# A change to a kernel

A Trainium2 kernel in raw Bass. Each change is traced through the code before it is run; then its result is given, and at the end why.

## The inputs

From the reference program:

~~~python
D_MODEL = 1024
BATCH = 1
SEQ = 256
DEPTH = 2
MIX_WIDTH = D_MODEL
HEAD_DIM = 64
ATTN_WIDTH = D_MODEL // 2
N_Q_HEADS = ATTN_WIDTH // HEAD_DIM
N_KV_HEADS = N_Q_HEADS // 4
KV_WIDTH = N_KV_HEADS * HEAD_DIM
WINDOW = 128
BLOCK = 128
ROPE_THETA = 500000.0
ROPE_DIM = HEAD_DIM // 4
CONV_WIDTH = D_MODEL // 4
CONV_K = 3
POOL_WIDTH = D_MODEL // 4
POOL_WINDOWS = (2, 4, 8, 16)
POOL_GROUP = POOL_WIDTH // len(POOL_WINDOWS)
IN_WIDTH = ATTN_WIDTH + 2 * KV_WIDTH + 3 * CONV_WIDTH + POOL_WIDTH
IN_SPLITS = (ATTN_WIDTH,
             ATTN_WIDTH + KV_WIDTH,
             ATTN_WIDTH + 2 * KV_WIDTH,
             ATTN_WIDTH + 2 * KV_WIDTH + CONV_WIDTH,
             ATTN_WIDTH + 2 * KV_WIDTH + 2 * CONV_WIDTH,
             ATTN_WIDTH + 2 * KV_WIDTH + 3 * CONV_WIDTH)
PEER_HEADS = 8
PEER_NKEYS = 128
PEER_EXPERTS = PEER_NKEYS * PEER_NKEYS
PEER_QDIM = 256
PEER_TOPK = 16
PEER_CHUNK = 128
EPS = 1e-6
MASK_VALUE = -1e30
RMS_EPS = 1e-6
Q_BLOCK = 128
def setup_inputs(seed=0):
    out = dict(first_inputs(seed))
    for name, value in second_inputs(seed + 1).items():
        if name != "x":
            out[name + "_2"] = value
    return out
def setup_inputs(seed=0):
    import zlib
    import numpy as np
    out = dict(_drawn_inputs(seed))
    spreads = {}
    factors = {'norm1_g': 3.192,
     'norm2_g': 20.043,
     'q_norm_g': 8.0,
     'k_norm_g': 8.0,
     'attn_sink': 8.0,
     'mla_q_norm_2': 5.907,
     'mla_kv_norm_2': 2.963,
     'pool_scale': 2.942,
     'rel_bias_2': 3.349,
     'norm_mix_post_2': 6.021,
     'norm_mlp_pre_2': 5.667,
     'norm_mlp_post_2': 6.268,
     'diff_lambda_2': 6.849,
     'diff_subln_2': 8.0}
    for name, (base, spread) in spreads.items():
        noise = np.random.default_rng([zlib.crc32(name.encode()), seed]).standard_normal(out[name].shape)
        drawn = base * np.exp(spread * noise) if base else spread * noise
        out[name] = __import__('jax').numpy.asarray(drawn.astype(out[name].dtype))
    for name, factor in factors.items():
        out[name] = (out[name] * factor).astype(out[name].dtype)
    return out
~~~

## The kernel

This version passes the check below. Parts that the changes do not touch are left out, as marked.

~~~python
from contextlib import ExitStack
import numpy as np
import concourse.bass as bass
from concourse import mybir
F32 = mybir.dt.float32
F32R = mybir.dt.float32r
I32 = mybir.dt.int32
U32 = mybir.dt.uint32
ALU = mybir.AluOpType
ACT = mybir.ActivationFunctionType
X = mybir.AxisListType.X
P = 128
D = 1024
S = 256
T = S // P
KD = D // P
DEPTH = 2
# ... lines 18 to 23 left out
NKEYS = 128
PLACES = 2
HALVES = ((0, 0), (0, 1), (1, 0))
# ... lines 27 to 29 left out
DH, MH, LH = 4, 4, 8
NOPE, ROPE2, VD = 64, 32, 64
LQ = NOPE + ROPE2
# ... lines 33 to 35 left out
BW = 512
# ... lines 37 to 41 left out
ARENA = 39424
N_CONSTS = 7
ROUND_MAGIC = 1.5 * 2 ** 23
class Ring:
    def __init__(self, full, free, uses, per_full=1):
        self.full, self.free, self.per_full = full, free, per_full
        self.at, self.per, self.base = {}, {}, {}
# ... lines 49 to 55 left out
    def buf(self, block, name):
        return self.at[block, name][0]
    def count(self, block, l, name):
        return self.base[block] + l * self.per[block] + self.at[block, name][1] + 1
    def free_at(self, block, l, name):
        return self.free[self.buf(block, name)], self.count(block, l, name)
    def full_at(self, block, l, name, more=0):
        return self.full[self.buf(block, name)], (self.count(block, l, name) + more) * self.per_full
    def emptied_at(self, block, l, name):
        return self.free[self.buf(block, name)], self.count(block, l, name) + 1
    def full_sem(self, block, name):
        return self.full[self.buf(block, name)]
    def free_sem(self, block, name):
        return self.free[self.buf(block, name)]
class Signal:
    def __init__(self, sem, a=0, b=0, step=1, primed=0):
        self.sem, self.step, self.primed = sem, step, primed
        self.per = {"a": a, "b": b}
        self.base = {"a": 0, "b": DEPTH * a}
    def at(self, block, l, k):
        return self.sem, (self.base[block] + l * self.per[block] + k) * self.step + self.primed
    def two_before(self, block, l, k):
        return self.sem, self.base[block] + l * self.per[block] + k
class Region:
    def __init__(self, tensor, start=0):
        self.t, self.at = tensor, start
    def take(self, *shape):
        n = int(np.prod(shape))
        v = self.t[:, self.at:self.at + n]
        self.at += n
        if len(shape) == 2:
            v = v.rearrange("p (a b) -> p a b", a=shape[0])
        elif len(shape) == 3:
            v = v.rearrange("p (a b c) -> p a b c", a=shape[0], b=shape[1])
        elif len(shape) == 4:
            v = v.rearrange("p (a b c d) -> p a b c d", a=shape[0], b=shape[1], c=shape[2])
        return v
def spread(ap, axis, n):
    v = ap.unsqueeze(axis)
    shape = list(v.shape)
    shape[axis] = n
    return v.broadcast_to(shape)
# ... lines 98 to 104 stand in the diff
ACCS = {
    "a": [f"ada{i}" for i in range(12)] + [f"in{i}" for i in range(4)] + ["pool0", "pool1"]
         + [f"sc{i}" for i in range(4)] + ["out0", "out1", "wq0", "s0", "wq1", "s1", "wq2", "s2", "wq3", "s3"],
# ... lines 108 to 112 left out
TURNS = {
    "a": [f"h1_{i}" for i in range(4)] + ["keys", "q0", "q1", "k"] + [f"pv{g}" for g in range(4)]
         + ["mix0", "mix1"] + [f"h2_{i}" for i in range(4)] + ["pairs0", "pairs1"],
    "b": [f"h_{i}" for i in range(4)] + [f"pv{g}" for g in range(4)] + ["cq", "ckv", "pv4", "pv5"]
         + [f"qm{i}" for i in range(4)] + [f"km{i}" for i in range(4)] + [f"pv{g}" for g in range(6, 10)]
# ... lines 118 to 127 stand in the diff
    for _name in SLABS[_block]:
# ... lines 129 to 132 left out
    "b": [f"pt{g}_{i}" for g in range(10) for i in range(2)],
# ... lines 134 to 140 stand in the diff
    with ctx:
        def sem(name):
            return ctx.enter_context(nc.semaphore(name))
        def sb(name, shape, dt=F32):
            return ctx.enter_context(nc.sbuf_tensor(name, shape, dt))
        acc = ctx.enter_context(nc.psum_tensor("acc", [P, 2, 4, S], F32))
        prob_ps = ctx.enter_context(nc.psum_tensor("prob_ps", [P, 2, 512], F32))
        turn_ps = ctx.enter_context(nc.psum_tensor("turn_ps", [P, 2, 512], F32))
        y_ps = acc[:].rearrange("p b (n x) s -> p b n (x s)", n=2)
        slabs = Ring([sem("slab_full0"), sem("slab_full1")], [None, None], SLABS, per_full=32)
        accs = Ring([sem("acc_full0"), sem("acc_full1")], [sem("acc_free0"), sem("acc_free1")], ACCS)
        turns = Ring([sem("turn_full0"), sem("turn_full1")], [sem("turn_free0"), sem("turn_free1")], TURNS)
# ... lines 153 to 158 left out
        v_hi = Signal(sem("v_hi"), a=NKEYS)
        v_lo = Signal(sem("v_lo"), a=NKEYS)
        c_exp = sem("c_exp")
# ... lines 162 to 168 stand in the diff
        rstd_ready = Signal(sem("rstd_ready"), a=3, b=6)
# ... lines 170 to 180 left out
        gated_rows = Signal(sem("gated_rows"), a=S // TOKG)
# ... lines 182 to 188 stand in the diff
        gelu_done = Signal(sem("gelu_done"), a=NKEYS)
        wt_ready = Signal(sem("wt_ready"), a=NKEYS)
        v_used = Signal(sem("v_used"), a=NKEYS)
        u_in = [Signal(sem(f"u_in{q}"), a=NKEYS // PLACES, step=16) for q in range(PLACES)]
        v_in = [Signal(sem(f"v_in{q}"), a=NKEYS // PLACES, step=16) for q in range(PLACES)]
# ... lines 194 to 211 left out
        passed = {e: sem(f"passed_{e}") for e in ("sp", "pe", "dve", "pool")}
        x = sb("x", [P, T, D])
        ident = sb("ident", [P, P])
        iota = sb("iota", [P, P])
        small = sb("small", [P, 1024])
        with ExitStack() as first:
            arena, slab, hT = (first.enter_context(nc.sbuf_tensor(n, shape, F32)) for n, shape in
                               (("arena", [P, ARENA]), ("slab", [P, 2, 4096]), ("hT", [P, KD, S])))
        with ExitStack() as second:
            def half(name, shape, dt=F32R):
                return second.enter_context(nc.sbuf_tensor(name, shape, dt))
# ... lines 223 to 228 left out
        expert_u = slab[:, 0, 0:2 * D].rearrange("p (q d) -> p q d", q=PLACES)
# ... lines 230 to 304 left out
        rd = Region(arena)
        bn = rd.take(T, D)
        wpre, wpost, wmpre, wmpost = rd.take(D), rd.take(D), rd.take(D), rd.take(D)
# ... lines 308 to 312 left out
        qk_at = rd.at
# ... lines 314 to 316 left out
        dv, mv = rd.take(T, 512), rd.take(T, 512)
        cc = rd.take(T, 416)
        g_at = rd.at
        gates = rd.take(T, NB * D)
# ... lines 321 to 328 stand in the diff
        pTb = rd.take(2, 4, 2, P)
        relu_b = Region(arena, rd.at - 2048).take(2, 4, S)
# ... lines 331 to 333 left out
        cqT, ckvT = rd.take(2, S), rd.take(S)
        assert rd.at <= ARENA, rd.at
        with ExitStack() as third:
            def place(name, *shape, dt=F32R):
                return third.enter_context(nc.sbuf_tensor(name, [P, *shape], dt))
# ... lines 339 to 343 left out
            place("beside_relu", hi_at - uT_at - 2 * (FF // P) * S, dt=F32)
            w_hi2 = place("w_hi2", 2048)
# ... lines 346 to 351 stand in the diff
        flip = Region(arena, g_at).take(P)
        onehot = Region(arena, g_at + 128).take(512)
# ... lines 354 to 358 left out
        def acc_nat(b, n=512):
            return acc[:, b].rearrange("p (t x) s -> p t (x s)", t=2)[:, :, 0:n]
# ... lines 361 to 388 left out
        def slab_at(name, block):
            return slab[:, slabs.buf(block, name), :]
# ... lines 391 to 402 left out
            sp.sem_inc(passed["sp"], 1)
        def load_halves(sp, block, name, halves):
            for dst, src in halves:
                sp.dma_start(dst, src).then_inc(slabs.full_sem(block, name), 16)
        def packed(block, l, name, n=4096, k=None, width=512):
            src = io[f"pack_{block}"][l][:, PACK_AT[block][name]:PACK_AT[block][name] + n]
            dst = slab_at(name, block)
            if k is None:
                return [(dst[:, a:a + n // 2], src[:, a:a + n // 2]) for a in (0, n // 2)]
            dst = dst.rearrange("p (k n) -> p k n", n=512)[:, 0:k, 0:width]
            src = src.rearrange("p (k n) -> p k n", k=k)
            return [(dst[:, a:a + k // 2], src[:, a:a + k // 2]) for a in (0, k // 2)]
        def slabs_a(sp, l):
            for i, name in enumerate(SLABS["a"]):
                wait_slab_free(sp, "a", l, i)
                if name == "in3":
                    halves = packed("a", l, name, n=2048, k=KD, width=256)
# ... lines 420 to 426 stand in the diff
            for q in range(PLACES):
# ... lines 428 to 434 stand in the diff
                sp.wait_ge(*v_lo.at("a", l, i - 1))
                sp.sem_inc(passed["sp"], 1)
# ... lines 437 to 452 left out
        def mlp_high(u):
# ... lines 454 to 459 stand in the diff
                    sp.wait_ge(*mlp_half.at("b", l, MLP.index(name) - 1))
                    sp.sem_inc(passed["sp"], 1)
                else:
# ... lines 463 to 472 stand in the diff
                    s = MLP.index(name)
                    dst, src = slab_at(name, "b"), mlp_source(name, l)
                    sp.dma_start(dst[:, 0:2048], src(0)).then_inc(slabs.full_sem("b", name), 16)
                    if s >= 2:
                        wait_slab_free(sp, "b", l, i)
                    sp.dma_start(dst[:, 2048:4096], src(1)).then_inc(slabs.full_sem("b", name), 16)
# ... lines 479 to 482 left out
        def _(sp):
            sp.dma_start(x[:], io["x"][0].rearrange("(t p) d -> p t d", p=P)).then_inc(x_in, 16)
# ... lines 485 to 487 left out
                sp.sem_inc(passed["sp"], 1)
# ... lines 489 to 492 left out
                sp.sem_inc(passed["sp"], 1)
# ... lines 494 to 497 left out
        def _(pe):
# ... lines 499 to 507 left out
            def gemm_nat(block, l, use, name=None, a=0, n=512, lhs=None):
                name = name or use
                w = w8(block, name)
                pe.wait_ge(*slabs.full_at(block, l, name))
                pe.wait_ge(*accs.free_at(block, l, use))
                dst = acc_nat(accs.buf(block, use))
                matmul_nat(dst, hT if lhs is None else lhs, lambda k: w(k, a, n), n)\
                    .then_inc(accs.full_sem(block, use), 1)
# ... lines 516 to 519 left out
            def gemm_T(block, l, use):
                w = w8(block, use)
                pe.wait_ge(*slabs.full_at(block, l, use))
                pe.wait_ge(*accs.free_at(block, l, use))
# ... lines 524 to 529 stand in the diff
                for i, src in enumerate(blocks):
                    ins = pe.transpose(turn_ps[0:rows, b, i * P:i * P + P], src, ident[:])
                ins.then_inc(turns.full_sem(block, use), 1)
# ... lines 533 to 536 left out
            def wait_turned(block, l, *uses):
                for u in uses:
                    pe.wait_ge(*turns.emptied_at(block, l, u))
            def score(block, l, g):
                d = group(block, g)
                use = f"sc{g}"
                pe.wait_ge(*accs.free_at(block, l, use))
# ... lines 544 to 579 left out
            with pe.Fori(0, DEPTH) as l:
# ... lines 581 to 684 left out
                        ins.then_inc(gates_full.sem, 1)
# ... lines 686 to 701 stand in the diff
                    if not (isinstance(i, int) and i < 2):
# ... lines 703 to 707 left out
                    ins.then_inc(am_full.sem, 1)
                def combine(i, m, first=False, last=False):
# ... lines 710 to 718 left out
                        ins.then_inc(y_full.sem, 1)
# ... lines 720 to 739 stand in the diff
                combine(NKEYS - 2, 2)
                combine(NKEYS - 1, 3, last=True)
# ... lines 742 to 754 left out
            with pe.Fori(0, DEPTH) as l:
# ... lines 756 to 789 stand in the diff
                turn("b", l, "ckv", [bt[:, t, 0:P] for t in range(T)])
# ... lines 791 to 821 stand in the diff
                         rows=LQ)
                pe.wait_ge(*qk_ready.at("b", l, 4))
                for i in range(4):
                    turn("b", l, f"km{i}", [kf[:, t, (2 * i + c) * LQ:(2 * i + c + 1) * LQ] for c in range(2) for t in range(T)],
# ... lines 826 to 840 stand in the diff
# ... lines 841 to 847 left out
                for c in range(NB):
                    wait_turned("b", l, f"bt{2 * c}", f"bt{2 * c + 1}")
                    pe.wait_ge(*slabs.full_at("b", l, f"br{c}"))
                    w = slab_at(f"br{c}", "b").rearrange("p (k n) -> p k n", k=4)
                    for n in range(GC):
                        use = f"br{c}_{n}"
                        pe.wait_ge(*accs.free_at("b", l, use))
# ... lines 855 to 902 left out
        def keep_turned(eng, block, l, use, dst, rows=P, n=512):
            eng.wait_ge(*turns.full_at(block, l, use))
            src = turn_ps[0:rows, turns.buf(block, use), 0:n]
            if len(dst.shape) == 3:
                src = src.rearrange("p (k s) -> p k s", k=dst.shape[1])
            copy(eng, dst, src).then_inc(turns.free_sem(block, use), 1)
        def copy(eng, dst, src):
            return eng.copy(dst, src) if eng is nc.scalar else eng.tensor_copy(dst, src)
# ... lines 911 to 916 left out
        def _(act):
            act = nc.scalar
            def load(sem, dst, src):
                act.dma_start(dst, src).then_inc(sem, 16)
            def wide(row, n):
                return row.unsqueeze(0).broadcast_to([P, n])
# ... lines 923 to 955 left out
            with act.Fori(0, DEPTH) as l:
# ... lines 957 to 1008 left out
                act.copy(hTr[:, 0], hT[:]).then_inc(htr_hi.sem, 1)
# ... lines 1010 to 1013 left out
                act.wait_ge(*turns.emptied_at("a", l, "pairs1"))
                with act.Fori(0, S // TOKG // STEP) as it:
                    for j in range(STEP):
                        n = it * STEP + j
# ... lines 1018 to 1026 stand in the diff
                        act.wait_ge(*wt_ready.at("a", l, i - 1))
                    act.activation(ga[:, m % 2, :], prob_ps[:, m % 2, 0:S], ACT.Gelu).then_inc(gelu_done.sem, 1)
                def v_high(i, m, place):
                    act.wait_ge(*v_in[m % 2].at("a", l, place + 1))
# ... lines 1031 to 1046 stand in the diff
                v_high(NKEYS - 1, 3, (NKEYS - 1) // 2)
# ... lines 1048 to 1059 left out
            act.wait_ge(t5_done, 8)
# ... lines 1061 to 1076 stand in the diff
                    use = f"g{i}"
# ... lines 1078 to 1124 stand in the diff
                for c in range(NB):
                    keep_turned(act, "b", l, f"bt{2 * c}", brT[:, 4 * c:4 * c + 2])
# ... lines 1127 to 1130 left out
                def slab_high(i):
                    act.wait_ge(*slabs.full_at("b", l, MLP[i]))
                    for u in (2 * i, 2 * i + 1):
                        if u >= 3:
                            before = MLP[(u - 3) // 2]
# ... lines 1136 to 1187 left out
        def _(dve_):
# ... lines 1189 to 1305 left out
            with dve.Fori(0, DEPTH) as l:
# ... lines 1307 to 1458 left out
                    dve.drain()
# ... lines 1460 to 1467 stand in the diff
                    g = ga[:, m % 2, :]
# ... lines 1469 to 1499 left out
            dve.tensor_copy(t5row[0:8, :], acc_nat(0)[0:8, 0, :]).then_inc(t5_kept, 1)
# ... lines 1501 to 1505 left out
            with dve.Fori(0, DEPTH) as l:
# ... lines 1507 to 1514 stand in the diff
                dve.tensor_tensor(prod, d4[:, :, 0], d4[:, :, 1], ALU.mult)
# ... lines 1516 to 1518 left out
                dve.wait_ge(*lam_exp.at("b", l, 1))
# ... lines 1520 to 1530 stand in the diff
                mean_squares(cc[:, :, 0:QR], bt2, QR)
# ... lines 1532 to 1540 left out
                keep_turned(dve, "b", l, "ckv", ckvT, n=S)
# ... lines 1542 to 1547 stand in the diff
                dve.wait_ge(*rstd_ready.at("b", l, 3))
                oh = ob[:, :, 0:BW].rearrange("p t (h e) -> p t h e", e=P)
# ... lines 1550 to 1557 left out
                dve.wait_ge(*accs.emptied_at("b", l, "uq1"))
                q4 = qn.rearrange("p t (h e) -> p t h e", e=LQ)
                rt = [bn[:, i // 2, 256 * (i % 2):256 * (i % 2) + 256].rearrange("p (t h e) -> p t h e", t=T, h=LH) for i in range(4)]
                rotate(q4[:, :, :, NOPE:NOPE + 16], q4[:, :, :, NOPE + 16:LQ], cosB, sinB, rt).then_inc(qk_ready.sem, 1)
                dve.wait_ge(*accs.emptied_at("b", l, "misc1"))
# ... lines 1563 to 1565 left out
                rotate(k1, k2, cosB, sinB, rt)
# ... lines 1567 to 1572 stand in the diff
                for t in range(T):
# ... lines 1574 to 1585 stand in the diff
                    attended("b", l, g)
# ... lines 1587 to 1589 left out
                for c in range(NB):
                    for n in range(GC):
                        use, cols = f"br{c}_{n}", slice(512 * n, 512 * n + 512)
                        dve.wait_ge(*accs.full_at("b", l, use))
                        if c == 0 and n == 0:
                            dve.wait_ge(*accs.emptied_at("b", l, "g5"))
# ... lines 1596 to 1620 left out
                for g in (1, 3):
# ... lines 1622 to 1627 stand in the diff
                scaled("b", l, 5, bn, x, wmpre).then_inc(h_ready.sem, 1)
                def slab_low(i):
                    for u in (2 * i, 2 * i + 1):
                        dve.wait_ge(*mlp_hi.at("b", l, u + 1))
                        dve.tensor_tensor(mlp_operand(u, 1), mlp_raw(MLP[i])(u % 2), mlp_high(u).bitcast(F32),
                                          ALU.subtract).then_inc(mlp_lo.sem, 1)
                slab_low(0)
                for g in range(4):
                    dve.wait_ge(*hm_hi.at("b", l, g + 1))
                    hi, lo = (r[:, 2 * g:2 * g + 2].rearrange("p k s -> p (k s)") for r in hm_r)
                    dve.tensor_tensor(lo, turn_ps[:, turns.buf("b", f"hm_{g}"), :], hi.bitcast(F32), ALU.subtract)\
                        .then_inc(turns.free_sem("b", f"hm_{g}"), 1)
# ... lines 1640 to 1655 left out
def constants():
# ... lines 1657 to 1661 left out
    for g, w in enumerate((2, 4, 8, 16)):
        for t in range(S):
            lo, hi = max(t - w // 2, 0), min(t + w // 2, S)
# ... lines 1665 to 1674 left out
    return {
# ... lines 1676 to 1682 left out
        "k_freqs": np.concatenate([500000.0 ** (-np.arange(0, 16, 2) / 16), 10000.0 ** (-np.arange(16) * 2.0 / 32)]).astype(np.float32),
# ... lines 1684 to 1689 stand in the diff
        parts = []
        for name in SLABS["a"]:
# ... lines 1692 to 1694 left out
        out.append(np.concatenate(parts, axis=1))
    return np.stack(out)
def folded(w):
    return w.reshape(-1, P, w.shape[1]).transpose(1, 0, 2).reshape(P, -1)
def pack_b(w):
    cols = {"dq": 0, "dk": 512, "dv": 1024, "mq": 1536, "mk": 2048, "mv": 2560, "misc": 3072}
    out = []
    for l in range(DEPTH):
        parts = []
        for name in SLABS["b"]:
# ... lines 1705 to 1714 stand in the diff
                a = 512 * int(name[2:])
                parts.append(folded(w["w_out_2"][l][:, a:a + 512]))
# ... lines 1717 to 1719 left out
            else:
                a = 512 * int(name[2:])
                parts += [folded(w["w_down_2"][l][a:a + 512, 512 * h:512 * h + 512]) for h in range(2)]
# ... lines 1723 to 1734 stand in the diff
        a = np.ascontiguousarray(a)
        arrays[f"in_{name}"] = a
        io[name] = nc.dram_tensor(f"in_{name}", a.shape, mybir.dt.from_np(a.dtype), kind="ExternalInput").ap()
# ... lines 1738 to 1741 left out
~~~

## The check

Each version is built for the chip and then run in the instruction-level simulator with its race detector on. The run must end, and the outputs must be finite and agree with the reference within bounds. A version can fail by a data race, a semaphore race, a deadlock, NaN or inf, wrong values, a read of memory that it has not written, or a refusal by the build. The simulator fills memory that was never written with NaN and refuses most reads of bytes that still belong to an earlier tile. The race detector takes semaphore waits and drains, with what follows from them, as order. Queue order serves between TensorE's matmuls and transposes, except in the row-tile case below; on another engine it does not order a compute instruction's write after an earlier compute instruction's read, whatever the distance. It also counts as data races, when nothing orders them, two engines on one PSUM bank and 32-partition quadrant, reads included; two matmuls from different row tiles of one tiling mode into one bank and quadrant; and two Pool instructions in which different Q7 cores both read or both write the same 16 partitions, the cores being counted from each operand's start partition. A wait on an engine's compute instruction covers its earlier compute instructions. Most reads of SBUF or PSUM bytes last written under another tensor's name are refused, padding included.

## Change 1, to the kernel above

~~~diff
--- before.py
+++ after.py
@@ -98,7 +98,7 @@
 SLABS = {
     "a": [f"ada{i}" for i in range(12)] + [f"in{i}" for i in range(4)] + ["out0", "out1"]
          + [f"wq{i}" for i in range(4)],
-    "b": ["dq", "dk", "dv", "mq", "mk", "mv", "misc", "g0", "uq", "g1", "ukv", "g2", "g3", "g4", "g5"]
+    "b": ["dq", "dk", "dv", "mq", "mk", "mv", "misc"] + [f"g{i}" for i in range(6)]
          + [f"br{c}" for c in range(NB)] + ["wo0", "wo1"] + [f"up{i}" for i in range(8)]
          + [f"dn{i}" for i in range(8)],
 }
@@ -118,10 +118,12 @@
          + [f"bt{i}" for i in range(6)] + [f"mx_{i}" for i in range(4)] + [f"hm_{i}" for i in range(4)],
 }
 MLP = SLABS["b"][-16:]
+PROJ = SLABS["b"][:13]
+TURNED = ("dq", "dk", "mq", "mk")
 def slab_widths(block, name):
     if block == "a":
         return KD * 256 if name == "in3" else 4096
-    return {"misc": KD * 416, "uq": 2 * 768, "ukv": 1024}.get(name, 4096)
+    return {"misc": KD * 416}.get(name, 4096)
 PACK_AT = {}
 for _block in SLABS:
     PACK_AT[_block], _at = {}, 0
@@ -134,7 +136,7 @@
 }
 SLAB_ENDS = {
     "a": {},
-    "b": {"misc": "misc1", "uq": "uq1", "ukv": "ukv1", "br0": "br0_1", "br1": "br1_1", "br2": "br2_1", "dn7": "dn1"},
+    "b": {"misc": "misc1", "br0": "br0_1", "br1": "br1_1", "br2": "br2_1", "dn7": "dn1"},
 }
 def two_blocks(nc, io, out):
     ctx = ExitStack()
@@ -162,7 +164,13 @@
         angle_ready = sem("angle_ready")
         trig_done = sem("trig_done")
         half_ready = sem("half_ready")
-        params = Signal(sem("params"), a=14, b=8, step=16)
+        params = Signal(sem("params"), a=14, b=5, step=16)
+        post_gains = Signal(sem("post_gains"), b=3, step=16)
+        up_weights = Signal(sem("up_weights"), b=4, step=16)
+        h_hi = Signal(sem("h_hi"), b=4)
+        proj_hi = Signal(sem("proj_hi"), b=26)
+        proj_lo = Signal(sem("proj_lo"), b=26)
+        proj_half = Signal(sem("proj_half"), b=13)
         mod_bias = Signal(sem("mod_bias"), a=1, step=16)
         pre_gain = Signal(sem("pre_gain"), b=1, step=16)
         var_ready = Signal(sem("var_ready"), a=3, b=6)
@@ -182,7 +190,6 @@
         plain_rows = Signal(sem("plain_rows"), a=S // TOKG)
         gates_full = Signal(sem("gates_full"), a=S // TOKG, primed=2)
         gates_kept = Signal(sem("gates_kept"), a=S // TOKG, primed=2)
-        ut_full = Signal(sem("ut_full"), a=NKEYS)
         ut_act = Signal(sem("ut_act"), a=NKEYS)
         ut_dve = Signal(sem("ut_dve"), a=NKEYS)
         am_full = Signal(sem("am_full"), a=NKEYS)
@@ -321,8 +328,10 @@
         uT_at = g_at
         q_at = rd.at
         qn = rd.take(T, LH * LQ)
+        kf_at = rd.at
+        kf = rd.take(T, LH * LQ)
         kv = rd.take(T, LH * 128)
-        kf = rd.take(T, LH * LQ)
+        wuq = Region(arena, kf_at).take(2, LH * LQ)
         brT = Region(arena, q_at).take(12, S)
         ob = rd.take(T, NB * BW)
         smb = rd.take(2, 4, S)
@@ -346,6 +355,13 @@
             place("beside_high", ARENA - hi_at - 2048, dt=F32)
             slab_lo = place("slab_lo", 2, 4096)
             hm_lo_r = place("hm_lo_r", KD, S)
+        with ExitStack() as fourth:
+            arena_r, slab_r, hT_hi = (fourth.enter_context(nc.sbuf_tensor(n, shape, F32R)) for n, shape in
+                                      (("arena_r", [P, ARENA]), ("slab_r", [P, 2, 4096]), ("hT_hi", [P, KD, S])))
+        hT_lo = Region(arena_r, T * D).take(KD, S)
+        late, heads_a, heads_b, values_dv = T * D + 2 * D, qk_at, qk_at + 2048, qk_at + 4096
+        hi_places = [g_at + 2048 * (u % 3) for u in range(14)]
+        hi_places += [late, heads_a, values_dv, heads_b, late, heads_a, values_dv, late, q_at, values_dv, late, q_at]
         w_hi = [w_hi01[:, 0], w_hi01[:, 1], w_hi2[:]]
         hm_r = [hm_hi_r, hm_lo_r]
         skewed = Region(arena, q_at).take(8, T, S)
@@ -420,7 +436,7 @@
                 else:
                     halves = packed("a", l, name)
                 load_halves(sp, "a", name, halves)
-            u = io["peer_u"][l].rearrange("(n p) d -> n p d", p=P)
+            u = io["peer_u"][l]
             v = io["peer_v"][l].rearrange("(n p) d -> n p d", p=P)
             sp.wait_ge(*accs.full_at("a", l, "wq2"))
             sp.sem_inc(passed["sp"], 1)
@@ -428,7 +444,7 @@
                 sp.dma_start(expert_u[:, q], u[q]).then_inc(u_in[q].sem, 16)
                 sp.dma_start(expert_v[:, q], v[q]).then_inc(v_in[q].sem, 16)
             def next_u(i, q):
-                sp.wait_ge(*ut_full.at("a", l, i - 1))
+                sp.wait_ge(*ut_dve.at("a", l, i - 1))
                 sp.sem_inc(passed["sp"], 1)
                 sp.dma_start(expert_u[:, q], u[i]).then_inc(u_in[q].sem, 16)
             def next_v(i, q):
@@ -454,6 +470,23 @@
             return w_hi[u % 3].rearrange("p (k n) -> p k n", k=KD if u < 16 else 4)
         def mlp_operand(u, part):
             return mlp_high(u) if part == 0 else mlp_raw(MLP[u // 2], slab_lo)(u % 2)
+        def proj_half_of(tensor, u):
+            name = PROJ[u // 2]
+            v = tensor[:, slabs.buf("b", name), :].rearrange("p (k n) -> p k n", k=KD)
+            if name in TURNED:
+                return v[:, :, 256 * (u % 2):256 * (u % 2) + 256]
+            return v[:, 4 * (u % 2):4 * (u % 2) + 4, 0:416 if name == "misc" else 512]
+        def proj_raw(u):
+            return proj_half_of(slab, u)
+        def proj_low(u):
+            return proj_half_of(slab_r, u)
+        def proj_high(u):
+            name = PROJ[u // 2]
+            v = arena_r[:, hi_places[u]:hi_places[u] + 2048]
+            v = v.rearrange("p (k n) -> p k n", k=KD if name in TURNED else 4)
+            return v[:, :, 0:416] if name == "misc" else v
+        def proj_operand(u, part):
+            return proj_low(u) if part else proj_high(u)
         def slabs_b(sp, l):
             for i, name in enumerate(SLABS["b"]):
                 if name in MLP[2:]:
@@ -463,10 +496,6 @@
                     wait_slab_free(sp, "b", l, i)
                 if name == "misc":
                     halves = packed("b", l, name, n=KD * 416, k=KD, width=416)
-                elif name == "uq":
-                    halves = packed("b", l, name, n=2 * 768)
-                elif name == "ukv":
-                    halves = packed("b", l, name, n=1024)
                 else:
                     halves = packed("b", l, name)
                 if name[:2] in ("up", "dn"):
@@ -524,6 +553,35 @@
                 for j in range(4):
                     ins = columns_T(acc[:, accs.buf(block, use), j, :], w, hT, j * P)
                 ins.then_inc(accs.full_sem(block, use), 1)
+            hT_r = (hT_hi, hT_lo)
+            def proj_T(l, name):
+                u0 = 2 * PROJ.index(name)
+                pe.wait_ge(*accs.free_at("b", l, name))
+                for h in range(2):
+                    pe.wait_ge(*proj_lo.at("b", l, u0 + h + 1))
+                    for j in range(2):
+                        for k in range(KD):
+                            for n, (wp, hp) in enumerate(HALVES):
+                                ins = pe.matmul(acc[:, accs.buf("b", name), 2 * h + j, :],
+                                                proj_operand(u0 + h, wp)[:, k, j * P:j * P + P], hT_r[hp][:, k, :],
+                                                start=(k == 0 and n == 0), stop=(k == KD - 1 and n == 2))
+                    ins.then_inc(*((accs.full_sem("b", name), 1) if h else (proj_half.sem, 1)))
+            def proj_nat(l, use, name, a=0, n=512, again=False):
+                u0 = 2 * PROJ.index(name)
+                pe.wait_ge(*accs.free_at("b", l, use))
+                dst = acc_nat(accs.buf("b", use))
+                for h in range(2):
+                    pe.wait_ge(*proj_lo.at("b", l, u0 + h + 1))
+                    for t in range(T):
+                        for k in range(4):
+                            for m, (wp, hp) in enumerate(HALVES):
+                                ins = pe.matmul(dst[:, t, 0:n], hT_r[hp][:, 4 * h + k, t * P:t * P + P],
+                                                proj_operand(u0 + h, wp)[:, k, a:a + n],
+                                                start=(h == 0 and k == 0 and m == 0), stop=(h == 1 and k == 3 and m == 2))
+                    if h:
+                        ins.then_inc(accs.full_sem("b", use), 1)
+                    elif not again:
+                        ins.then_inc(proj_half.sem, 1)
             def turn(block, l, use, blocks, rows=P):
                 pe.wait_ge(*turns.free_at(block, l, use))
                 b = turns.buf(block, use)
@@ -686,16 +744,6 @@
                 pe.wait_ge(*gates_kept.at("a", l, S // TOKG))
                 pe.wait_ge(*accs.emptied_at("a", l, "s3"))
                 wait_turned("a", l, "pairs0", "pairs1")
-                def turn_u(i, m):
-                    u = expert_u[:, m % 2]
-                    pe.wait_ge(*u_in[m % 2].at("a", l, i // 2 + 1 if isinstance(i, int) else loop_var[0] * 2 + (3 + m // 2)))
-                    if not (isinstance(i, int) and i == 0):
-                        pe.wait_ge(*ut_act.at("a", l, i))
-                        pe.wait_ge(*ut_dve.at("a", l, i))
-                    for k in range(KD):
-                        ins = pe.transpose(turn_ps[:, k // 4, (k % 4) * P:(k % 4 + 1) * P], u[:, k * P:k * P + P], ident[:])
-                    ins.then_inc(ut_full.sem, 1)
-                loop_var = [None]
                 def activations(i, m):
                     pe.wait_ge(*ut_act.at("a", l, i + 1))
                     pe.wait_ge(*ut_dve.at("a", l, i + 1))
@@ -720,20 +768,14 @@
                     else:
                         ins.then_inc(v_used.sem, 1)
                 pe.wait_ge(*htr_lo.at("a", l, 1))
-                turn_u(0, 0)
-                turn_u(1, 1)
                 activations(0, 0)
-                turn_u(2, 2)
                 activations(1, 1)
                 combine(0, 0, first=True)
-                turn_u(3, 3)
                 activations(2, 2)
                 combine(1, 1)
                 with pe.Fori(0, NKEYS // 4 - 1) as it:
-                    loop_var[0] = it
                     for j in range(4):
                         i = it * 4 + (3 + j)
-                        turn_u(i + 1, (4 + j) % 4)
                         activations(i, (3 + j) % 4)
                         combine(i - 1, (2 + j) % 4)
                 activations(NKEYS - 1, 3)
@@ -756,34 +798,34 @@
                 pe.wait_ge(*h_ready.at("b", l, 1))
                 turn_rows("b", l, "h_", bn)
                 wait_turned("b", l, "h_2", "h_3")
-                gemm_T("b", l, "dq")
-                gemm_T("b", l, "dk")
+                proj_T(l, "dq")
+                proj_T(l, "dk")
                 pe.wait_ge(*accs.emptied_at("b", l, "dq"))
                 pe.wait_ge(*accs.emptied_at("b", l, "dk"))
                 score("b", l, 0)
-                gemm_nat("b", l, "dv")
+                proj_nat(l, "dv", "dv")
                 turn_probs("b", l, 0)
                 pe.wait_ge(*accs.emptied_at("b", l, "dv"))
                 score("b", l, 1)
                 values("b", l, 0)
-                gemm_T("b", l, "mq")
+                proj_T(l, "mq")
                 turn_probs("b", l, 1)
                 score("b", l, 2)
                 values("b", l, 1)
-                gemm_T("b", l, "mk")
+                proj_T(l, "mk")
                 turn_probs("b", l, 2)
                 score("b", l, 3)
                 values("b", l, 2)
-                gemm_nat("b", l, "mv")
+                proj_nat(l, "mv", "mv")
                 turn_probs("b", l, 3)
                 pe.wait_ge(*accs.emptied_at("b", l, "mk"))
                 score("b", l, 4)
                 values("b", l, 3)
-                gemm_nat("b", l, "misc0", "misc", 0, 384)
+                proj_nat(l, "misc0", "misc", 0, 384)
                 pe.wait_ge(*accs.emptied_at("b", l, "mv"))
                 turn_probs("b", l, 4)
                 score("b", l, 5)
-                gemm_nat("b", l, "misc1", "misc", 384, 32)
+                proj_nat(l, "misc1", "misc", 384, 32, again=True)
                 pe.wait_ge(*qk_ready.at("b", l, 1))
                 turn("b", l, "cq", [bt2[:, t, c * P:c * P + P] for c in range(2) for t in range(T)])
                 pe.wait_ge(*qk_ready.at("b", l, 2))
@@ -791,31 +833,28 @@
                 values("b", l, 4)
                 turn_probs("b", l, 5)
                 values("b", l, 5)
-                gemm_nat("b", l, "g0")
+                proj_nat(l, "g0", "g0")
                 wait_turned("b", l, "cq", "ckv")
-                pe.wait_ge(*slabs.full_at("b", l, "uq"))
-                wq2 = slab_at("uq", "b")[:, 0:2 * 768].rearrange("p (k n) -> p k n", k=2)
+                pe.wait_ge(*up_weights.at("b", l, 4))
                 for i, (a, n) in enumerate(((0, 512), (512, 256))):
                     use = f"uq{i}"
                     pe.wait_ge(*accs.free_at("b", l, use))
                     dst = acc_nat(accs.buf("b", use))
                     for t in range(T):
                         for k in range(2):
-                            ins = pe.matmul(dst[:, t, 0:n], cqT[:, k, t * P:t * P + P], wq2[:, k, a:a + n],
+                            ins = pe.matmul(dst[:, t, 0:n], cqT[:, k, t * P:t * P + P], wuq[:, k, a:a + n],
                                             start=(k == 0), stop=(k == 1))
                     ins.then_inc(accs.full_sem("b", use), 1)
-                gemm_nat("b", l, "g1")
-                pe.wait_ge(*slabs.full_at("b", l, "ukv"))
-                wkv = slab_at("ukv", "b")
+                proj_nat(l, "g1", "g1")
                 for i in range(2):
                     use = f"ukv{i}"
                     pe.wait_ge(*accs.free_at("b", l, use))
                     dst = acc_nat(accs.buf("b", use))
                     for t in range(T):
-                        ins = pe.matmul(dst[:, t, :], ckvT[:, t * P:t * P + P], wkv[:, 512 * i:512 * i + 512],
+                        ins = pe.matmul(dst[:, t, :], ckvT[:, t * P:t * P + P], ob[:, i, 2 * BW:3 * BW],
                                         start=True, stop=True)
                     ins.then_inc(accs.full_sem("b", use), 1)
-                gemm_nat("b", l, "g2")
+                proj_nat(l, "g2", "g2")
                 pe.wait_ge(*qk_ready.at("b", l, 3))
                 for i in range(4):
                     turn("b", l, f"qm{i}", [qn[:, t, (2 * i + c) * LQ:(2 * i + c + 1) * LQ] for c in range(2) for t in range(T)],
@@ -826,15 +865,15 @@
                          rows=LQ)
                 wait_turned("b", l, "km2", "km3")
                 score("b", l, 6)
-                gemm_nat("b", l, "g3")
+                proj_nat(l, "g3", "g3")
                 turn_probs("b", l, 6)
                 score("b", l, 7)
                 values("b", l, 6)
-                gemm_nat("b", l, "g4")
+                proj_nat(l, "g4", "g4")
                 turn_probs("b", l, 7)
                 score("b", l, 8)
                 values("b", l, 7)
-                gemm_nat("b", l, "g5")
+                proj_nat(l, "g5", "g5")
                 turn_probs("b", l, 8)
                 score("b", l, 9)
                 values("b", l, 8)
@@ -1018,9 +1057,11 @@
                         act.wait_ge(*gates_full.at("a", l, n + 1))
                         src = prob_ps[:, j % 2, :].rearrange("p (q e) -> p e q", q=TOKG)
                         act.copy(G[:, :, bass.ds(n * TOKG, TOKG)], src).then_inc(gates_kept.sem, 1)
-                def u_high(i, m):
-                    act.wait_ge(*ut_full.at("a", l, i + 1))
-                    act.copy(utr[:, m % 2, 0], turn_ps[:].rearrange("p b s -> p (b s)")).then_inc(ut_act.sem, 1)
+                def u_high(i, m, place):
+                    act.wait_ge(*u_in[m % 2].at("a", l, place + 1))
+                    if not (isinstance(i, int) and i < 2):
+                        act.wait_ge(*am_full.at("a", l, i - 1))
+                    act.copy(utr[:, m % 2, 0], expert_u[:, m % 2]).then_inc(ut_act.sem, 1)
                 def gelu(i, m):
                     act.wait_ge(*am_full.at("a", l, i + 1))
                     if not (isinstance(i, int) and i < 2):
@@ -1031,16 +1072,16 @@
                     if not (isinstance(i, int) and i == 0):
                         act.wait_ge(*v_used.at("a", l, i))
                     act.copy(vr[:, 0], expert_v[:, m % 2]).then_inc(v_hi.sem, 1)
-                u_high(0, 0)
+                u_high(0, 0, 0)
                 act.wait_ge(*htr_lo.at("a", l, 1))
                 for i in range(3):
-                    u_high(i + 1, i + 1)
+                    u_high(i + 1, i + 1, (i + 1) // 2)
                     gelu(i, i)
                     v_high(i, i, i // 2)
                 with act.Fori(0, NKEYS // 4 - 1) as it:
                     for j in range(4):
                         i = it * 4 + (3 + j)
-                        u_high(i + 1, j)
+                        u_high(i + 1, j, it * 2 + (4 + j) // 2)
                         gelu(i, (3 + j) % 4)
                         v_high(i, (3 + j) % 4, it * 2 + (3 + j) // 2)
                 gelu(NKEYS - 1, 3)
@@ -1061,16 +1102,39 @@
             with act.Fori(0, DEPTH) as l:
                 pr = params.sem
                 load(pre_gain.sem, wpre, wide(io["norm_mix_pre_2"][l], D))
-                for dst, name in ((wpost, "norm_mix_post_2"), (wmpre, "norm_mlp_pre_2"),
-                                  (wmpost, "norm_mlp_post_2")):
-                    load(pr, dst, wide(io[name][l], D))
                 load(pr, subln, wide(io["diff_subln_2"][l], P))
                 load(pr, cqg, wide(io["mla_q_norm_2"][l], QR))
                 load(pr, ckvg, wide(io["mla_kv_norm_2"][l], KVR))
                 load(pr, dlam.rearrange("p a e -> p (a e)"), wide(io["diff_lambda_2"][l].rearrange("a e -> (a e)"), 4 * HD))
                 load(pr, lamc, wide(io["k_lam"][l], 2))
-                for g in (0, 2):
-                    keep_turned(act, "b", l, f"h_{g}", hT[:, 2 * g:2 * g + 2, :])
+                for k in range(2):
+                    load(up_weights.sem, wuq[:, k], io["mla_w_uq_2"][l][k * P:k * P + P])
+                for i in range(2):
+                    load(up_weights.sem, ob[:, i, 2 * BW:3 * BW], io["mla_w_ukv_2"][l][:, 512 * i:512 * i + 512])
+                def proj_split(u):
+                    name = PROJ[u // 2]
+                    act.wait_ge(*slabs.full_at("b", l, name))
+                    before = u - 3 if u < 14 else {18: 14, 19: 15, 20: 16, 21: 18, 23: 20, 24: 21, 25: 22}.get(u, -1)
+                    if before >= 0 and before % 2 == 0:
+                        act.wait_ge(*proj_half.at("b", l, before // 2 + 1))
+                    elif before >= 0:
+                        use = PROJ[before // 2]
+                        act.wait_ge(*accs.full_at("b", l, SLAB_ENDS["b"].get(use, use)))
+                    if u == 15:
+                        act.wait_ge(*accs.full_at("b", l, "sc3"))
+                    elif u == 16:
+                        act.wait_ge(*turns.full_at("b", l, "pv5"))
+                    elif u == 17:
+                        act.wait_ge(*accs.full_at("b", l, "sc5"))
+                    elif u == 22:
+                        act.wait_ge(*turns.full_at("b", l, "km3"))
+                    act.copy(proj_high(u), proj_raw(u)).then_inc(proj_hi.sem, 1)
+                for u in range(3):
+                    proj_split(u)
+                for g in range(4):
+                    act.wait_ge(*turns.full_at("b", l, f"h_{g}"))
+                    act.copy(hT_hi[:, 2 * g:2 * g + 2].rearrange("p k s -> p (k s)"),
+                             turn_ps[:, turns.buf("b", f"h_{g}"), :]).then_inc(h_hi.sem, 1)
                 act.wait_ge(*lam_dot.at("b", l, 1))
                 act.activation(lexp, ldot, ACT.Exp).then_inc(lam_exp.sem, 1)
                 def gate_kept(i):
@@ -1078,47 +1142,73 @@
                     act.wait_ge(*accs.full_at("b", l, use))
                     act.activation(gates[:, :, 512 * i:512 * i + 512], nat("b", use), ACT.Tanh, scale=0.5)\
                         .then_inc(accs.free_sem("b", use), 1)
+                proj_split(3)
                 keep_acc("b", l, "dq", (dqT, whole("b", "dq")))
+                proj_split(4)
+                proj_split(5)
                 keep_acc("b", l, "dk", (dkT, whole("b", "dk")))
                 exps("b", l, 0)
+                proj_split(6)
+                proj_split(7)
                 keep_acc("b", l, "dv", (dv, nat("b", "dv")))
                 keep_probs(act, "b", l, 0, 0)
                 exps("b", l, 1)
+                proj_split(8)
+                proj_split(9)
                 keep_acc("b", l, "mq", (mqT, whole("b", "mq")))
                 keep_probs(act, "b", l, 1, 0)
                 act.wait_ge(*turns.full_at("b", l, "pv0"))
                 exps("b", l, 2)
+                proj_split(10)
+                proj_split(11)
                 keep_acc("b", l, "mk", (mkT, whole("b", "mk")))
                 keep_probs(act, "b", l, 2, 0)
                 exps("b", l, 3)
+                proj_split(12)
+                proj_split(13)
                 keep_acc("b", l, "mv", (mv, nat("b", "mv")))
                 keep_probs(act, "b", l, 3, 0)
                 exps("b", l, 4)
+                proj_split(14)
+                proj_split(15)
                 keep_acc("b", l, "misc0", (cc[:, :, 0:384], nat("b", "misc0", 384)))
                 keep_probs(act, "b", l, 4, 0)
                 exps("b", l, 5)
                 keep_acc("b", l, "misc1", (cc[:, :, 384:416], nat("b", "misc1", 32)))
                 keep_turned(act, "b", l, "cq", cqT)
                 keep_probs(act, "b", l, 5, 0)
+                proj_split(16)
+                proj_split(17)
                 gate_kept(0)
                 keep_acc("b", l, "uq0", (qn[:, :, 0:512], nat("b", "uq0")))
                 keep_acc("b", l, "uq1", (qn[:, :, 512:768], nat("b", "uq1", 256)))
+                proj_split(18)
+                proj_split(19)
                 gate_kept(1)
                 keep_acc("b", l, "ukv0", (kv[:, :, 0:512], nat("b", "ukv0")))
                 keep_acc("b", l, "ukv1", (kv[:, :, 512:1024], nat("b", "ukv1")))
+                proj_split(20)
+                proj_split(21)
                 gate_kept(2)
                 for i in (0, 2):
                     keep_turned(act, "b", l, f"qm{i}", qmT[0:LQ, 2 * i:2 * i + 2], rows=LQ)
                 for i in (0, 2):
                     keep_turned(act, "b", l, f"km{i}", kmT[0:LQ, 2 * i:2 * i + 2], rows=LQ)
                 exps("b", l, 6)
+                proj_split(22)
+                proj_split(23)
                 gate_kept(3)
                 keep_probs(act, "b", l, 6, 0)
                 exps("b", l, 7)
+                proj_split(24)
+                proj_split(25)
                 gate_kept(4)
                 keep_probs(act, "b", l, 7, 0)
                 exps("b", l, 8)
                 gate_kept(5)
+                for dst, name in ((wpost, "norm_mix_post_2"), (wmpre, "norm_mlp_pre_2"),
+                                  (wmpost, "norm_mlp_post_2")):
+                    load(post_gains.sem, dst, wide(io[name][l], D))
                 keep_probs(act, "b", l, 8, 0)
                 exps("b", l, 9)
                 keep_probs(act, "b", l, 9, 0)
@@ -1460,8 +1550,8 @@
                 dve.wait_ge(*gates_kept.at("a", l, S // TOKG))
                 def u_low(i, m):
                     dve.wait_ge(*ut_act.at("a", l, i + 1))
-                    dve.tensor_tensor(utr[:, m % 2, 1], turn_ps[:].rearrange("p b s -> p (b s)"),
-                                      utr[:, m % 2, 0].bitcast(F32), ALU.subtract).then_inc(ut_dve.sem, 1)
+                    dve.tensor_tensor(utr[:, m % 2, 1], expert_u[:, m % 2], utr[:, m % 2, 0].bitcast(F32),
+                                      ALU.subtract).then_inc(ut_dve.sem, 1)
                 def weighted(i, m):
                     dve.wait_ge(*gelu_done.at("a", l, i + 1))
                     row = G[:, i, :] if isinstance(i, int) else G[:, bass.ds(i, 1), :].rearrange("p a s -> p (a s)")
@@ -1507,8 +1597,17 @@
                 mean_squares(x, bn, D).then_inc(var_ready.sem, 1)
                 dve.wait_ge(*pre_gain.at("b", l, 1))
                 scaled("b", l, 1, bn, x, wpre).then_inc(h_ready.sem, 1)
-                for g in (1, 3):
-                    keep_turned(dve, "b", l, f"h_{g}", hT[:, 2 * g:2 * g + 2, :])
+                def proj_rest(*halves):
+                    for u in halves:
+                        dve.wait_ge(*proj_hi.at("b", l, u + 1))
+                        dve.tensor_tensor(proj_low(u), proj_raw(u), proj_high(u).bitcast(F32), ALU.subtract)\
+                            .then_inc(proj_lo.sem, 1)
+                proj_rest(0, 1, 2)
+                for g in range(4):
+                    dve.wait_ge(*h_hi.at("b", l, g + 1))
+                    hi, lo = (r[:, 2 * g:2 * g + 2].rearrange("p k s -> p (k s)") for r in (hT_hi, hT_lo))
+                    dve.tensor_tensor(lo, turn_ps[:, turns.buf("b", f"h_{g}"), :], hi.bitcast(F32), ALU.subtract)\
+                        .then_inc(turns.free_sem("b", f"h_{g}"), 1)
                 dve.wait_ge(*params.at("b", l, params.per["b"]))
                 d4 = dlam.rearrange("p (a b) e -> p a b e", a=2)
                 prod = bt[:, 0, 0:2 * HD].rearrange("p (a e) -> p a e", a=2)
@@ -1520,11 +1619,14 @@
                 dve.tensor_tensor(neglam, lexp[:, 1:2], lexp[:, 0:1], ALU.subtract)
                 dve.drain()
                 dve.tensor_tensor(neglam, neglam, lamc[:, 0:1], ALU.subtract)
+                proj_rest(3, 4, 5)
                 masked("b", l, 0)
                 for g in range(4):
+                    proj_rest(6 + 2 * g, 7 + 2 * g)
                     sums("b", l, g)
                     masked("b", l, g + 1)
                     attended("b", l, g)
+                proj_rest(14, 15)
                 sums("b", l, 4)
                 masked("b", l, 5)
                 dve.wait_ge(*accs.emptied_at("b", l, "misc0"))
@@ -1542,6 +1644,7 @@
                 attended("b", l, 4)
                 sums("b", l, 5)
                 attended("b", l, 5)
+                proj_rest(16, 17)
                 dve.drain()
                 sq3 = bn[:, :, 0:512]
                 square_means(sq3, ob[:, :, 0:BW], T * DH, P).then_inc(var_ready.sem, 1)
@@ -1567,6 +1670,7 @@
                 dve.wait_ge(*accs.emptied_at("b", l, "ukv0"))
                 dve.wait_ge(*accs.emptied_at("b", l, "ukv1"))
                 dve.sem_inc(passed["dve"], 1)
+                proj_rest(18, 19)
                 kf4 = kf.rearrange("p t (h e) -> p t h e", e=LQ)
                 kv4 = kv.rearrange("p t (h e) -> p t h e", e=128)
                 dve.drain()
@@ -1574,12 +1678,15 @@
                     dve.tensor_copy(kf4[:, t, :, 0:NOPE], kv4[:, t, :, 0:NOPE])
                     ins = dve.tensor_copy(kf4[:, t, :, NOPE:LQ], spread(cc[:, t, 384:416], 1, LH))
                 ins.then_inc(qk_ready.sem, 1)
+                proj_rest(20, 21)
                 for i in (1, 3):
                     keep_turned(dve, "b", l, f"qm{i}", qmT[0:LQ, 2 * i:2 * i + 2], rows=LQ)
                 for i in (1, 3):
                     keep_turned(dve, "b", l, f"km{i}", kmT[0:LQ, 2 * i:2 * i + 2], rows=LQ)
                 masked("b", l, 6)
                 for g in range(6, 10):
+                    if g < 8:
+                        proj_rest(10 + 2 * g, 11 + 2 * g)
                     sums("b", l, g)
                     if g < 9:
                         masked("b", l, g + 1)
@@ -1622,6 +1729,7 @@
                     keep_turned(dve, "b", l, f"mx_{g}", hT[:, 2 * g:2 * g + 2, :])
                 dve.wait_ge(*accs.emptied_at("b", l, "wo0"))
                 dve.wait_ge(*accs.emptied_at("b", l, "wo1"))
+                dve.wait_ge(*post_gains.at("b", l, 3))
                 add_normed(4, wpost)
                 dve.drain()
                 mean_squares(x, bn, D).then_inc(var_ready.sem, 1)
@@ -1684,6 +1792,8 @@
         "k_neghalf": np.full(32, -0.5, np.float32),
         "k_lam": np.array([[v, 1.0 - v] for v in lam], np.float32),
     }
+def turned_blocks(u):
+    return u.reshape(DEPTH, NKEYS, NKEYS, KD, P).transpose(0, 1, 4, 3, 2).reshape(DEPTH, NKEYS, P, D)
 def pack_a(w):
     out = []
     for l in range(DEPTH):
@@ -1705,10 +1815,6 @@
             if name in cols or name[0] == "g":
                 a = cols[name] if name in cols else 3488 + 512 * int(name[1:])
                 parts.append(folded(w["w_in_2"][l][:, a:a + (416 if name == "misc" else 512)]))
-            elif name == "uq":
-                parts.append(folded(w["mla_w_uq_2"][l]))
-            elif name == "ukv":
-                parts.append(folded(w["mla_w_ukv_2"][l]))
             elif name.startswith("br"):
                 parts.append(folded(w["w_branch_2"][l][int(name[2:])]))
             elif name.startswith("wo"):
@@ -1723,12 +1829,13 @@
         out.append(np.concatenate(parts, axis=1))
     return np.stack(out)
 PACKED_A = ("w_ada", "w_in", "w_out", "peer_wq")
-PACKED_B = ("w_in_2", "mla_w_uq_2", "mla_w_ukv_2", "w_branch_2", "w_out_2", "w_up_2", "w_down_2")
+PACKED_B = ("w_in_2", "w_branch_2", "w_out_2", "w_up_2", "w_down_2")
 def kernel(**inputs):
     import concourse.bacc as bacc
     from concourse.bass_utils import run_bass_kernel_spmd
     nc = bacc.Bacc("TRN2", target_bir_lowering=False, num_devices=1)
     arrays, io = {}, {}
+    inputs["peer_u"] = turned_blocks(np.asarray(inputs["peer_u"]))
     inputs["pack_a"] = pack_a({n: np.asarray(inputs.pop(n)) for n in PACKED_A})
     inputs["pack_b"] = pack_b({n: np.asarray(inputs.pop(n)) for n in PACKED_B})
     for name, a in {**inputs, **constants()}.items():
~~~

### Trace

**Step 1. The hunks in order.**
- SLABS b drops `uq`, `ukv`: 34 slabs instead of 36. `PROJ` = 13 names, u = 0..25.
- `slab_widths`, `SLAB_ENDS`: both names leave.
- Semaphores: `params` b=5; new `post_gains`, `up_weights`, `h_hi`, `proj_hi`, `proj_lo`, `proj_half`; `ut_full` removed.
- Arena: `kf` goes before `kv`; `wuq` on `kf`.
- `arena_r`, `slab_r`, `hT_hi`; `hT_lo`; `hi_places`.
- SP: `peer_u` unrearranged; `next_u` waits `ut_dve`.
- PE: `proj_T`, `proj_nat`; `turn_u` removed; uq and ukv read `wuq` and `ob`.
- ACT: `u_high` from `expert_u`; moved loads; `proj_split`.
- DVE: `u_low`, `proj_rest`, low halves of h, the `post_gains` wait.
- Host: `turned_blocks`, `pack_b`, PACKED_B.

**Step 2. Host layout of u.** Element (p, k, e) of block n becomes `u[n*128+e, k*128+p]`. The removed transposes put the transpose of `u[:, k*P:k*P+P]` at column k*128. The values are identical.

**Step 3. The u pipeline.** `u_high` places: i=0,1 give place 0; i=2,3 place 1; loop i+1 = 4it+4+j gives 2it+(4+j)//2; the last, i=127, gives place 63 and wait 64. Reuse of `utr[:, m%2, 0]` at i≥2 waits `am_full` i-1, so activations(i-2) has finished, and it waited for `ut_dve`. `u_low` gains the same order through `ut_act`. `next_u(i)` waits `ut_dve` i-1: block i-2 has been read by DVE, and by ACT before it.
Waits lost with `turn_u`: `u_high(0)` had inherited PE's gates, s3 and pairs waits. ACT has itself passed pairs1 emptied and every `gates_full` before it, and PE waits on its own. That covers the visible chain. The exact place of `utr` is left out.

**Step 4. Ring parity.** Slabs go 36 to 34, both even; br0 moves from index 15 to 13, still buffer 1. MLP starts at 18 instead of 20. Free waits of the PROJ slabs use ACCS names that all occur; misc uses misc1.

**Step 5. Names and space of the fourth set.** `third` closes before `fourth` opens with the three sizes of `first`, in the same order, so the bases coincide. `proj_low` overwrites in place: DVE reads `slab`, writes `slab_r`, same bytes and same pattern. ACT's raw read ended before `proj_hi`. PE reads only `slab_r`; the next DMA rewrites `slab`. misc touches columns 0:416 in all three views. `hT` is rewritten by the mx copies before wo reads it.

**Step 6. hT halves.** Arena offsets: bn 0..2048, wpre 2048, wpost 3072, wmpre 4096, wmpost 5120. `hT_lo` covers 2048..4096. Does DVE overwrite wpre after its own read with nothing between? `h_ready` leads to the PE turns, to ACT's `h_hi`, to DVE's wait: ordered. ACT and DVE read one turn bank one after the other through `h_hi`; `turns.free` gets one increment per use. wpost is loaded after g5 is full, when PE has finished with `hT_lo`.

**Step 7. High places.** u=0..13 rotate over g_at + {0, 2048, 4096}, exactly the 6144 words of `gates`. Split u waits for u-3: u=3 waits half 1 of dq, u=4 waits dq full, u=13 waits mv's half (count 6). misc1 rereads u=12,13; the first gates write follows g0 full, later on PE. `late` is 4096..6144: users 14, 18, 21, 24, each waiting for the one before; the wmpre/wmpost loads follow g5 full. u=15 on dq/dk bytes waits sc3; u=17 waits sc5; u=16 on dv/mv waits pv5; u=22 on q_at waits km3 full, after which qn and kf are dead. u=25 waits g4's half, count 12. brT copies wait for turns issued after g5. The lines placing dqT to mkT, qmT and kmT are left out; the offsets fit four tensors of 1024 words, then dv and mv. If qmT and kmT share the heads' bytes, u=15, 17 and 19 are read by g2 at the latest, before the qm turns.

**Step 8. PSUM groups.** `proj_T`: rows 2h and 2h+1 share a bank, yet j=0 ends before j=1 starts, so clearing its has_written bits harms nothing (PSUM page of the Trainium skill: the first matmul clears the bank's bits, not its data). `proj_nat`: t=0 and t=1 have separate banks and stay open over h legally. Each group has one start.

**Step 9. Counts.** `proj_half`: 13 names, misc1 silent through `again`. `proj_hi` and `proj_lo`: 26 each, both in order 0..25 (DVE: 0-2, 3-5, 6-13, 14-15, 16-17, 18-19, 20-21, 22-25). `params` in b: subln, cqg, ckvg, dlam, lamc = 5. `up_weights` 4, `post_gains` 3, all awaited in full.

**Step 10. Deadlock.**
- Start: splits 0-2 need slabs dq and dk only. Split 3 needs dq's first half, which needs lo 1 and hT, both ahead.
- g=0: ACT exps0 needs masked(0), which precedes DVE's `proj_rest(6, 7)`. Split 7 needs dv's first half, which needs lo 5, done, and comes before turn_probs(0) on PE.
- g=3: split 13 needs mv's half; PE reaches mv after values 2, with lo 11 done.
- Middle: split 16 needs pv5; ACT has kept probs 5, and DVE does sums 5 before `proj_rest(16, 17)`.
- uq/ukv: DVE waits ukv1 emptied before 18,19; ACT's split 21 needs g2's half, needing lo 19, which DVE supplies without hi 22.
- Last: split 25 needs g4's half, needing lo 23, done at g=6.

No cycle appears.

**Step 11. wuq and the ukv weights.** `wuq` is 1536 words, exactly `kf`. kf is written after ukv1 emptied, behind uq on PE. `ob[:, i, 1024:1536]` is outside `ob[:, :, 0:BW]` and appears to be written first by groups 6-9, after ukv. At l=0 `act.wait_ge(t5_done, 8)` stands before the loop; whether it covers the last read of `skewed` is left out. At l=1 the old code loaded wmpost at this spot, which needed DVE finished with layer 0, hence PE's dn as well; the tail wait itself is unseen. `bt` and `bt2` are placed in omitted lines.

**Step 12. Operands.** The new products are float32r on both sides; each operand is written by a copy or subtract with float32r output. The three products (HALVES) match the MLP's method, so precision should hold. uq and ukv stay float32. PE never reads PSUM, and no Pool work is added.

**Step 13. Weighing.** No fault follows from the printed lines. The riskiest new access is the early DMA into `wuq` over kf and skewed bytes, closed by `t5_done` at l=0 and, by inference, by the tail wait at l=1. Next come the heads' bytes reused as high places, closed by the sc3, sc5, pv5 and km3 waits. The forecast is a pass, with some doubt left for the omitted layout.

Verdict before the run: it passes the check (chance of passing: 73 in 100).

### Result

The version passed the check. It also gave the right result on a Trainium2 chip.

## Why change 1 passed

A near version deadlocked:

~~~text
DeadlockException: Deadlock detected!
simulate(): machine quiescent with 43 timeline(s) still parked — deadlock:
  core 0 I-2494: parked on SemWait { wait: SyncWait { sync_type: semaphore, id: 130, ant_name: Some("proj_lo"), wait_mode: sem_ge_reg, wait_value: None, wait_reg: Some("PE_tmp_2491") }, receive_overhead_ns: 29 }
  core 0 I-2511: parked
~~~

From that version to this one:

~~~diff
--- before.py
+++ after.py
@@ -1609,5 +1609,4 @@
                     dve.tensor_tensor(lo, turn_ps[:, turns.buf("b", f"h_{g}"), :], hi.bitcast(F32), ALU.subtract)\
                         .then_inc(turns.free_sem("b", f"h_{g}"), 1)
-                proj_rest(3)
                 dve.wait_ge(*params.at("b", l, params.per["b"]))
                 d4 = dlam.rearrange("p (a b) e -> p a b e", a=2)
@@ -1621,5 +1620,5 @@
                 dve.drain()
                 dve.tensor_tensor(neglam, neglam, lamc[:, 0:1], ALU.subtract)
-                proj_rest(4, 5)
+                proj_rest(3, 4, 5)
                 masked("b", l, 0)
                 for g in range(4):
~~~

The delicate place is the first meeting of ACT and DVE after the h turns. ACT issues `proj_split` for 0, 1, 2 and the four `h_hi` copies, then stops at `act.wait_ge(*lam_dot.at("b", l, 1))`. Only after `lam_exp` does it reach `proj_split(3)`, which gives `proj_hi` its fourth increment of the layer. The `lam_dot` increment is in left-out DVE lines, likely just after the `prod` multiply.

The passing version puts `proj_rest(3, 4, 5)` after the `neglam` work. DVE therefore produces `lam_dot` and uses `lam_exp` before it waits for that fourth `proj_hi`. Split 3 also waits for `proj_half` 1, which PE can reach with `proj_lo` 1 and the turned h, both supplied earlier.

The near version had `proj_rest(3)` before the params wait. DVE then waits for `proj_hi` 4, ACT waits for `lam_dot`, and DVE would make `lam_dot` only later: a closed cycle. The message shows I-2494 parked on `proj_lo` with a PE register. That is likely the second half of dk, which needs the fourth `proj_lo`; PE is a victim, and the ACT and DVE waits are not named in the shown excerpt.

The rule comes from the code: each engine meets its waits in program order, so a wait may not precede the work its own producer needs.

The trace in hindsight. The forecast was right. Step 10 carried it, with the order of step 9, but for split 3 it checked only that "Split 3 needs dq's first half, which needs lo 1 and hT, both ahead". It never followed `lam_dot` and `lam_exp`, the exchange that broke the near version. Steps 3, 7 and 11 left open `utr`, the places of dqT to kmT, `skewed` and the tail wait; step 4 relied on unseen `ACCS` names for b. The clean simulator run settles these doubts for that check; the separate chip run gave the right result.

To carry over. When a new per-engine handoff is threaded into streams that already exchange a value both ways, list both engines' waits in program order around that exchange, and check that the new wait comes after whatever its producer needs first.
